# A change to a kernel

A Trainium2 kernel in Tile for eight cores. Each change is traced through the code before it is run; then its result is given, and at the end why.

## The inputs

From the reference program:

~~~python
D_MODEL = 1024
BATCH = 1
SEQ = 256
DEPTH = 2
GRID_W = 64
NA_HEADS = 4
NA_HEAD_DIM = 64
NA_KH = 8
NA_KW = 16
NA_QB = 16
MLA_HEADS = 4
MLA_Q_LORA = 256
MLA_KV_LORA = 128
MLA_NOPE = 64
MLA_ROPE = 32
MLA_V = 64
GQA_HEADS = 8
GQA_KV_HEADS = 2
GQA_HEAD_DIM = 64
N_BRANCHES = 3
FFN_HIDDEN = -(-8 * D_MODEL // (3 * 256)) * 256
Q_BLOCK = 128
ROPE_THETA = 10000.0
AXIAL_THETA = 10000.0
NORM_EPS = 1e-6
N_MOD = 6
kernel_name = "hybrid_na_mla_gqa_encoder"
_drawn_inputs = setup_float32
def setup_float32(seed: int = 0) -> dict:
    key = jax.random.key(0)
    ks = jax.random.split(key, 24)
    f32 = jnp.float32
    def w(k, shape, fan_in):
        return jax.random.normal(k, shape, f32) * fan_in ** -0.5
    def gain(k, shape):
        return 1.0 + 0.02 * jax.random.normal(k, shape, f32)
    L, D = DEPTH, D_MODEL
    return {
        "x": jax.random.normal(ks[0], (BATCH, SEQ, D), f32),
        "c": jax.random.normal(ks[1], (BATCH, D), f32),
        "ada_w": w(ks[2], (L, D, N_MOD * D), D),
        "ada_b": 0.02 * jax.random.normal(ks[3], (L, N_MOD * D), f32),
        "norm_mix_g": gain(ks[4], (L, D)),
        "norm_ffn_g": gain(ks[5], (L, D)),
        "w_in": w(ks[6], (L, D, _in_cols()), D),
        "na_rpb": 0.1 * jax.random.normal(ks[7], (L, NA_HEADS, 2 * NA_KH - 1, 2 * NA_KW - 1), f32),
        "mla_q_norm_g": gain(ks[8], (L, MLA_Q_LORA)),
        "mla_kv_norm_g": gain(ks[9], (L, MLA_KV_LORA)),
        "mla_w_uq": w(ks[10], (L, MLA_Q_LORA, MLA_HEADS * (MLA_NOPE + MLA_ROPE)), MLA_Q_LORA),
        "mla_w_ukv": w(ks[11], (L, MLA_KV_LORA, MLA_HEADS * (MLA_NOPE + MLA_V)), MLA_KV_LORA),
        "gqa_q_norm_g": gain(ks[12], (L, GQA_HEAD_DIM)),
        "gqa_k_norm_g": gain(ks[13], (L, GQA_HEAD_DIM)),
        "w_br_na": w(ks[14], (L, NA_HEADS * NA_HEAD_DIM, D), NA_HEADS * NA_HEAD_DIM),
        "w_br_mla": w(ks[15], (L, MLA_HEADS * MLA_V, D), MLA_HEADS * MLA_V),
        "w_br_gqa": w(ks[16], (L, GQA_HEADS * GQA_HEAD_DIM, D), GQA_HEADS * GQA_HEAD_DIM),
        "w_out": w(ks[17], (L, D, D), D),
        "ffn_w_gate_up": w(ks[18], (L, D, 2 * FFN_HIDDEN), D),
        "ffn_w_down": w(ks[19], (L, FFN_HIDDEN, D), FFN_HIDDEN),
        "final_norm_g": gain(ks[20], (D,)),
    }
def setup_float32(seed=0):
    import zlib
    import numpy as np
    out = dict(_drawn_inputs(seed))
    spreads = {}
    factors = {'norm_mix_g': 6.47,
     'norm_ffn_g': 3.02,
     'na_rpb': 4.574,
     'mla_q_norm_g': 8.0,
     'mla_kv_norm_g': 8.0,
     'gqa_q_norm_g': 8.0,
     'gqa_k_norm_g': 8.0,
     'final_norm_g': 2.969}
    for name, (base, spread) in spreads.items():
        noise = np.random.default_rng([zlib.crc32(name.encode()), seed]).standard_normal(out[name].shape)
        drawn = base * np.exp(spread * noise) if base else spread * noise
        out[name] = __import__('jax').numpy.asarray(drawn.astype(out[name].dtype))
    for name, factor in factors.items():
        out[name] = (out[name] * factor).astype(out[name].dtype)
    return out
def setup_inputs():
    return {k: jnp.asarray(v).astype(jnp.bfloat16) for k, v in setup_float32(0).items()}
~~~

## The kernel

This version passes the check below. Parts that the changes do not touch are left out, as marked.

~~~python
import numpy as np
import ml_dtypes
from concourse import mybir
import concourse.bass as bass
BF = mybir.dt.bfloat16
F16 = mybir.dt.float16
F32 = mybir.dt.float32
ACT = mybir.ActivationFunctionType
ALU = mybir.AluOpType
AX = mybir.AxisListType
ALL8 = ("core_a", "core_b", "hbm")
L, S, D = 2, 256, 1024
FH = 352
EPS = 1e-6
C_F, C_KR, C_KG, C_KN, C_QG, C_QN, C_VG, C_VN = 0, 48, 80, 144, 208, 336, 400, 464
WCOLS = 528
XS = 1.0 / 16
def input_shard_spec():
    return {
        "c": (None, ALL8),
        "ada_w": (None, ALL8, None),
        "w_br_na": (None, None, ALL8),
        "w_br_mla": (None, None, ALL8),
        "w_br_gqa": (None, None, ALL8),
        "w_out": (None, None, ALL8),
        "ffn_w_down": (None, None, ALL8),
    }
def _tables():
# ... lines 29 to 33 left out
    def group(pos):
        ang = (pos[:, None].astype(np.float32) * inv[None, :].astype(np.float32)).astype(np.float64)
        c, s = np.cos(ang), np.sin(ang)
        return np.concatenate([c, c], 1), np.concatenate([-s, s], 1)
# ... lines 38 to 60 left out
    m = np.tile(vflip, (2, 4)).astype(np.float32)
# ... lines 62 to 70 left out
def kernel(tc, ins, outs):
    nc = tc.nc
    ins = {k: v if isinstance(v, bass.AP) else v[:] for k, v in ins.items()}
    pe, dve, act, pool_e, sp = nc.tensor, nc.vector, nc.scalar, nc.gpsimd, nc.sync
# ... lines 75 to 80 left out
    with contextlib.ExitStack() as es:
        cp = es.enter_context(tc.sbuf_pool(name="cp", bufs=1))
        wk = es.enter_context(tc.sbuf_pool(name="wk", bufs=1))
        pp = es.enter_context(tc.psum_pool(name="pp", bufs=1))
        ET = mybir.EngineType
        es.enter_context(tc.manual_schedule(engines={ET.Activation, ET.PE, ET.DVE, ET.Pool, ET.SP}))
        def bank(i, shape, dt=F32, name="bk"):
            return pp.tile(shape, dt, name=name, tag=f"b{i}")
        def dma(out, in_, eng=None):
            in_ = in_ if isinstance(in_, bass.AP) else in_[:]
            (eng or sp).dma_start(out=out, in_=in_)
        def tables(name):
            act.preload_act_table_set(name)
        SILU, LNEXP = "silu_and_others", "natural_log_exp_and_others"
        xn = cp.tile([128, 2, D], BF, name="xn")
        tables(LNEXP)
        dma(xn[:, 0], ins["x"][0][0:128, :], act)
        HC = (118, 117, 117)
        ccol = cp.tile([128, 1], BF, name="ccol")
        dma(ccol[:], ins["c"].rearrange("o d -> d o"))
        ij = cp.tile([128, 2, 128], BF, name="ij")
        dma(ij[:], ij_d[:])
        adap = []
        def load_ada(l, q):
            adap.append(cp.tile([128, 2048], BF, name=f"ada{l}{q}", tag="adap", bufs=5))
            n = 1024 if l + q == 0 else 512
            for o in range(0, 2048, n):
                dma(adap[-1][:, o:o + n], ins["ada_w"][l][:, 2048 * q + o:2048 * q + o + n])
# ... lines 109 to 115 left out
        vec = cp.tile([128, 2, 128], BF, name="vec")
# ... lines 117 to 137 left out
        gr = cp.tile([1, 2, L, 64], BF, name="gr")
        dma(gr[:, 0], ins["gqa_q_norm_g"].unsqueeze(0), pool_e)
        dma(gr[:, 1], ins["gqa_k_norm_g"].unsqueeze(0), pool_e)
        for o_, i_ in vecs:
            dma(o_, i_, pool_e)
        ones = cp.tile([128, 512], BF, name="ones")
        dve.memset(ones[:], 1.0)
        nones = cp.tile([1, 128], BF, name="nones")
        dve.memset(nones[:], -1.0)
        ones32 = cp.tile([128, 128], F32, name="ones32")
        dve.memset(ones32[:], 1.0)
        epst = cp.tile([128, 2], F32, name="epst")
        dve.memset(epst[:, 0:1], EPS)
        dve.memset(epst[:, 1:2], EPS * XS * XS)
        def warm(n, b=7):
            ps = bank(b, [128, 512])
            for _ in range(n):
                pe.matmul(ps[:], lhsT=ones[:, 0:128], rhs=ones[:], start=True, stop=True)
        warm(9)
        ppid = pe.partition_id()
# ... lines 158 to 162 left out
        def load_attn(l, qs, part=("f", "k", "q"), eng=None, hk=hk):
            W = ins["w_in"][l].rearrange("(k p) f -> p k f", p=128)
            if wq[l] is None:
                wq[l] = cp.tile([128, 8, WCOLS], BF, name=f"wq{l}")
# ... lines 167 to 182 left out
        def load_v(l):
            W = ins["w_in"][l].rearrange("(k p) f -> p k f", p=128)
            t2 = ins["w_in"][l][:, 1696:1952].rearrange("(k p) (t f) -> p k t f", p=128, t=2)
            w = wq[l]
            for q in range(1 + l):
                ks = slice(4 * q, 4 * q + 4) if l else slice(0, 8)
                dma(w[:, ks, C_VG:C_VG + 64], t2[:, ks, 1, bass.ds(hk * 64, 64)])
                dma(w[:, ks, C_VN:C_VN + 64], W[:, ks, bass.ds(h * 64 + 512, 64)])
        def load_small(l, eng=None, h=h, hh=hh):
            rb[l] = cp.tile([128, 4, 64], BF, name=f"rb{l}")
            rp = ins["na_rpb"]
            for i in range(2):
                src = bass.AP(rp.tensor, l * 1860 + (5 - i) * 31 - 48,
                              [[465, 4], [62, 2], [1, 64], [31, 4], [1, 64]])
                dma(rb[l][64 * i:64 * i + 64],
                    src[bass.ds(h, 1), bass.ds(hh, 1)].rearrange("a b p r c -> (a b p) r c"), eng)
        def load_lat(l, h=h, eng=None):
            wukv[l] = cp.tile([128, 128], BF, name=f"wukv{l}")
            dma(wukv[l][:], ins["mla_w_ukv"][l][:, bass.ds(h * 128, 128)], eng)
            wuq[l] = cp.tile([128, 2, 96], BF, name=f"wuq{l}")
            wu = ins["mla_w_uq"][l].rearrange("(r a p) f -> a r p f", a=2, p=16)
            for a in range(2):
                dma(wuq[l][:, a], wu[a][:, :, bass.ds(h * 96, 96)], eng)
        def load_gate(l, bs=range(3)):
            if wgt[l] is None:
                wgt[l] = cp.tile([128, 8, 3, 128], BF, name=f"wgt{l}", tag="wgt")
            W = ins["w_in"][l].rearrange("(k p) f -> p k f", p=128)
            for b in bs:
                for q in range(2):
                    ks = slice(4 * q, 4 * q + 4)
                    dma(wgt[l][:, ks, b], W[:, ks, bass.ds(spid * 128 + (1952 + 1024 * b), 128)])
        def load_out(l):
            wbn[l] = cp.tile([128, 4, 128], BF, name=f"wbn{l}")
            dma(wbn[l][0:64], ins["w_br_na"][l].rearrange("(h p) f -> p h f", p=64))
            dma(wbn[l][64:128], ins["w_br_mla"][l].rearrange("(h p) f -> p h f", p=64))
            wbg[l] = cp.tile([128, 4, 128], BF, name=f"wbg{l}")
            wg_ = ins["w_br_gqa"][l].rearrange("(h p) f -> p h f", p=128)
            for q in range(2):
                dma(wbg[l][:, 2 * q:2 * q + 2], wg_[:, 2 * q:2 * q + 2])
            wo[l] = cp.tile([128, 8, 128], BF, name=f"wo{l}")
            w_ = ins["w_out"][l].rearrange("(k p) f -> p k f", p=128)
            for q in range(4):
                dma(wo[l][:, 2 * q:2 * q + 2], w_[:, 2 * q:2 * q + 2])
        def load_gu(l, qs):
            if wgu[l] is None:
                wgu[l] = cp.tile([128, 8, 2, FH], BF, name=f"wgu{l}", tag="wgu")
            W = ins["ffn_w_gate_up"][l].rearrange("(k p) f -> p k f", p=128)
            for gq in qs:
                g, q = gq // 4, gq % 4
                ks = slice(2 * q, 2 * q + 2)
                dma(wgu[l][:, ks, g], W[:, ks, bass.ds(spid * FH + 2816 * g, FH)])
        def load_down(l, qs=(0, 1, 2, 3, None), eng=None):
            if wdn[l] is None:
                wdn[l] = cp.tile([128, 8, 3, 128], BF, name=f"wdn{l}", tag="big3")
            wd = ins["ffn_w_down"][l].rearrange("(r q) f -> r q f", r=8)
            for q in qs:
                if q is None:
                    dma(wdn[l][117:118, :, 0], wd[:, 351:352].rearrange("r n f -> n r f"), eng)
                    continue
                rs_ = slice(2 * q, 2 * q + 2)
                dma(wdn[l][0:117, rs_].rearrange("p r c f -> p r (c f)"),
                    wd[rs_, 0:351].rearrange("r (n c) f -> n r (c f)", c=3), eng)
        nat = cp.tile([128, 2, 160], F32, name="nat")
# ... lines 246 to 249 left out
        load_v(0)
        qpid = pool_e.partition_id()
        q_h = pool_e.snap(qpid // 2)
        q_half = pool_e.snap(qpid % 2)
        q_hh = pool_e.snap(1 - q_half)
        load_lat(0)
        trt = cp.tile([128, 128], F32, name="trt")
        dma(trt[64:128, :], tr_d[bass.ds(half, 1)].rearrange("o p c -> (o p) c"))
        dve.memset(trt[0:64, :], 1.0)
        holds = cp.tile([1, 16], F16, name="holds")
        holds32 = cp.tile([1, 16], F32, name="holds32")
        hold_i = iter(range(16))
        def hold(t):
            i = next(hold_i)
            dma(holds[:, i:i + 1] if t.dtype == F16 else holds32[:, i:i + 1], t)
        load_gate(0, range(1))
        def pair(nm, shape, dt=F16):
            return [cp.tile(shape, dt, name=f"{nm}{l}") for l in range(L)]
        XW = 264
        mod0a = cp.tile([128, 9, 16], F32, name="mod0a")
        mod0b = cp.tile([128, 8, 32], F32, name="mod0b")
        mod1a = cp.tile([128, 8, 16], F32, name="mod1a")
        mod1b = cp.tile([128, 8, 32], F32, name="mod1b")
        both = lambda nm, shape: [cp.tile(shape, F16, name=nm)] * L
        fk = cp.tile([128, 256], F32, name="fk")
        fq = cp.tile([128, 2, 256], F32, name="fq")
# ... lines 276 to 279 left out
        h1 = [cp.tile([128, 8, (XW, 256)[u]], F16, name=f"h1{u}") for u in range(2)]
        sall = [cp.tile([8, 256], F32, name=f"sall{i}") for i in range(3)]
        stok = cp.tile([128, 8, 2], F32, name="stok")
        fin = cp.tile([128, 8, 2, 128], F16, name="fin")
        xo = cp.tile([128, 2, 128], BF, name="xo")
        shared = [mod0a, mod0b, mod1a, mod1b, fk, fq, oall[0], mall[0], xall[0]] + [a[0] for a in aall] + h1 + sall + [stok, fin]
        NS = 27
# ... lines 287 to 289 left out
        def gather(dst, src, pat="R p f -> S p R f"):
            s = cc.sems[next(sem_i)]
            inc = cc.remote_dma_broadcast_einops(dst, src, remote_sem=s, repeat=pat)
            cc.wait_inc(s, inc, acquire=[dst])
        def gather_f(src):
            s = cc.sems[next(sem_i)]
            pat = "R p f -> S (R p) f"
            inc = cc.remote_dma_broadcast_einops(fk[:], src[32:48], remote_sem=s, repeat=pat)
            cc.wait_inc(s, inc, acquire=[fk[:]])
            s = cc.sems[next(sem_i)]
            inc = 0
            for a in range(2):
                inc += cc.remote_dma_broadcast_einops(fq[:, a], src[16 * a:16 * a + 16], remote_sem=s, repeat=pat)
            cc.wait_inc(s, inc, acquire=[fq[:]])
        def bc(ap_, shape):
            return ap_.broadcast_to(shape)
        def stt(out, in0, scalar, in1, op0, op1, eng=None, **kw):
            (eng or dve).scalar_tensor_tensor(out, in0, scalar, in1, op0, op1, **kw)
        flat = lambda a: a.rearrange("p a b -> p (a b)")
        sc = cp.tile([128, 4], F32, name="sc")
        dve.tensor_scalar(sc[:, 0:1], ccol[:], -80.0, None, ALU.max)
        act.activation(sc[:, 1:2], sc[:, 0:1], ACT.Exp, scale=-1.0)
        dve.tensor_scalar(sc[:, 2:3], sc[:, 1:2], 1.0, None, ALU.add)
        dve.reciprocal(sc[:, 2:3], sc[:, 2:3])
        dve.tensor_tensor(sc[:, 3:4], sc[:, 2:3], ccol[:], ALU.mult)
        cs = cp.tile([128, 2], BF, name="cs")
# ... lines 316 to 318 left out
        id32 = cp.tile([128, 128], F32, name="id32")
        dve.tensor_copy(id32[:], ident)
        def mod_mm(ws, b, js=None, ps=None):
            n = 16 * len(ws)
            if ps is None:
                ps = bank(b, [128, n, 2])
            for j in js or range(n):
                pe.matmul(ps[:, j], lhsT=ws[j // 16][:, 128 * (j % 16):128 * (j % 16) + 128], rhs=cs[:],
                          start=True, stop=True)
            return ps
        def mod_send(ps, n, dst):
            m = wk.tile([128, n], F32, name=f"mp{n}")
            dve.tensor_reduce(out=m[:], in_=ps[:], axis=AX.X, op=ALU.add)
            gather(dst if isinstance(dst, bass.AP) else dst[:], m[:])
        mods = pair("mods", [128, 48], F32)
        def mod_sum(src, l, o, n):
            r_ = wk.tile([128, n], F32, name=f"mr{n}")
            dve.tensor_reduce(out=r_[:], in_=src[:].rearrange("p r f -> p f r"), axis=AX.X, op=ALU.add)
            b0 = rows["ada_b"] + 48 * l + o
            dve.tensor_tensor(mods[l][:, o:o + n], r_[:], vt[:, b0:b0 + n], ALU.add)
# ... lines 339 to 341 left out
        ssx = cp.tile([128, 3], F32, name="ssx")
        junk = [wk.tile([128, D], BF, name="junk", tag=("P", "PT")[t]) for t in range(2)]
# ... lines 344 to 352 left out
        lnx = wk.tile([128, 2], F32, name="lnx")
        rt0 = cp.tile([128, 3], F32, name="rt0")
        act.activation(lnx[:], ssx[:, 0:2], ACT.Ln, bias=epst[:, 1:2], scale=XS * XS / D)
        act.activation(rt0[:, 0:2], lnx[:], ACT.Exp, scale=-0.5)
        cosg, sing, wuqg, wukvg, rbm = ([None] * L for _ in range(5))
        g4 = lambda x: x.rearrange("p (g a b) -> p g a b", a=2, b=16)
        def prep_tab(l, b):
            tabs, muls = [], []
            for q in range(2):
# ... lines 362 to 364 left out
                def mm(o_, i_, sg):
                    pe.matmul(o_, lhsT=(ones, nones)[sg][0:1, 0:128], rhs=i_, start=True, stop=True)
                if q == 0:
                    mm(pk[:, :, 0:32], ones[0:1, 0:64].rearrange("o (t c) -> o t c", t=2), 0)
                    for o_, i_ in ((pk[:, :, 32:96], 1), (pq, 0)):
                        mm(o_, bc(gr[:, i_, l].unsqueeze(1), [1, 2, 64]), 0)
                else:
                    for a in range(2):
                        sg = 1 - a
# ... lines 374 to 377 left out
                t_ = cp.tile([128, 320], F32, name=f"tab{l}{q}")
# ... lines 379 to 384 left out
        def prep_w(l, part):
            if part == 0:
                wukvg[l] = cp.tile([128, 128], F32, name=f"wukvg{l}")
                r = rows["mkv"] + l
                pool_e.tensor_scalar(wukvg[l][:], wukv[l][:], vt[:, r:r + 1], None, ALU.mult)
                return
            wuqg[l] = cp.tile([128, 2, 128], F32, name=f"wuqg{l}")
            sc_ = 96.0 ** -0.5
            for k in range(2):
                g = vt[:, rows["mq"] + 2 * l + k:rows["mq"] + 2 * l + k + 1]
                pool_e.tensor_scalar(wuqg[l][:, k, 0:96], wuq[l][:, k], g, sc_, ALU.mult, ALU.mult)
                for p_ in range(2):
                    pool_e.tensor_copy(wuqg[l][:, k, 96 + 16 * p_:112 + 16 * p_],
                                       wuqg[l][:, k, 80 - 16 * p_:96 - 16 * p_])
        def prep_mask(l):
            e = pool_e if l else dve
            rbm[l] = cp.tile([128, 256], BF, name=f"rbm{l}")
            t_ = wk.tile([128, 256], BF, name="rbt")
            mk = lambda i: bc(mask[:, i].unsqueeze(1), [128, 4, 64])
            t3 = t_[:].rearrange("p (r c) -> p r c", r=4)
            e.tensor_tensor(t3, rb[l][:], mk(0), ALU.mult)
            e.tensor_tensor(rbm[l][:].rearrange("p (r c) -> p r c", r=4), t3, mk(1), ALU.add)
        mask = cp.tile([128, 2, 64], BF, name="mask")
        dma(mask[:], mask_d[:, :, 0:64], pool_e)
        load_small(0, pool_e, q_h, q_hh)
        vps = bank(2, [128, 2, 128], BF)
        for i in range(2):
            pe.transpose(vps[:, i], vec[:, i], ident)
        R0 = wk.tile([128, 256], F32, name="Rf", tag="Rf")
        vt = cp.tile([128, 256], F32, name="vt")
        dve.tensor_copy(vt[:], flat(vps[:]))
        b0 = rows["ada_b"]
        dve.tensor_copy(mod0a[:, 8, 0:8], vt[:, b0:b0 + 8])
        dve.tensor_scalar(mod0a[:, 8, 8:16], vt[:, b0 + 8:b0 + 16], 1.0, None, ALU.add)
        dg32 = cp.tile([128, 2, 128], F32, name="dg32")
        for t in range(2):
            pool_e.tensor_scalar(dg32[:, t], id32[:], rt0[:, t:t + 1], None, ALU.mult)
        dve.tensor_copy(rt0[:, 2:3], rt0[:, bass.ds(dhalf, 1)])
        id16 = cp.tile([128, 128], F16, name="id16")
        pool_e.tensor_copy(id16[:], ident)
        tab_mul = prep_tab(0, 6)
        warm(4, 3)
        tab_mul[0]()
        dve.tensor_reduce(out=mods[0][:, 0:16], in_=mod0a[:].rearrange("p r f -> p f r"), axis=AX.X, op=ALU.add)
        A0 = cp.tile([128, 8], F32, name="A0")
        stt(A0[:], mods[0][:, 8:16], XS, vt[:, rows["mix"]:rows["mix"] + 8], ALU.mult, ALU.mult)
        h0 = [cp.tile([128, 8, (XW, 256)[u]], F16, name=f"h0{u}") for u in range(2)]
        sh16 = [cp.tile([128, 8], F16, name=f"sh{l}") for l in range(L)]
        dve.tensor_copy(sh16[0][:], mods[0][:, 0:8])
        tab_mul[1]()
        for j in range(8):
            act.activation(h0[0][:, j, 0:256], xT[j % 4][:, j // 4], ACT.Copy, scale=A0[:, j:j + 1])
            stt(h0[1][:, j], xT[j % 4][:, j // 4], A0[:, j:j + 1], h0[0][:, j, 0:256], ALU.mult, ALU.subtract)
        dve.tensor_scalar(h0[0][:, :, 256:257], mods[0][:, 0:8].unsqueeze(2), 0.5, None, ALU.mult)
        Aown, gown = [[None, None] for _ in range(L)], [[None, None] for _ in range(L)]
        def own_cols_a():
            Aown[1][0] = cp.tile([128, 1], F32, name="Aown10")
            g0 = rows["mix"] + 8
            t_ = wk.tile([128, 8], F32, name="aown")
            stt(t_[:], mods[1][:, 8:16], 1.0, vt[:, g0:g0 + 8], ALU.add, ALU.mult)
            dve.tensor_scalar(Aown[1][0][:], t_[:, bass.ds(dpid, 1)], XS, None, ALU.mult)
        def own_cols(l, i):
            b = 24 * i
            if i == 1:
                Aown[l][i] = cp.tile([128, 1], F32, name=f"Aown{l}{i}")
                g0 = rows[("mix", "ffn")[i]] + 8 * l
                t_ = wk.tile([128, 8], F32, name="aown")
                stt(t_[:], mods[l][:, b + 8:b + 16], 1.0, vt[:, g0:g0 + 8], ALU.add, ALU.mult)
                dve.tensor_scalar(Aown[l][i][:], t_[:, bass.ds(dpid, 1)], XS, None, ALU.mult)
            gown[l][i] = cp.tile([128, 1], F32, name=f"gown{l}{i}")
            dve.tensor_scalar(gown[l][i][:], mods[l][:, b + 16:b + 24][:, bass.ds(dpid, 1)],
                              0.5 if i == 0 else 1.0, None, ALU.mult)
        btok = cp.tile([128, WCOLS], F32, name="btok")
        def attn_bias_rows():
            dve.tensor_copy(sh16[1][:], mods[1][:, 0:8])
            dve.tensor_scalar(h1[0][:, :, 256:257], mods[1][:, 0:8].unsqueeze(2), 0.5, None, ALU.mult)
        def ffn_bias(l):
            dve.tensor_copy(xall[l][:, :, 256:257], mods[l][:, 24:32].unsqueeze(2))
        def attn_bias_tok(l, a, n, b):
            ps = bank(b, [128, n])
            def mm(ks):
                for k in ks:
                    pe.matmul(ps[:], lhsT=bc(sh16[l][:, k:k + 1], [128, 128]), rhs=wq[l][:, k, a:a + n],
                              start=k == 0, stop=k == 7)
            return mm, lambda: (dve.tensor_copy if l else act.copy)(btok[:, a:a + n], ps[:])
        def rstd_mm(sa, b):
            ps = bank(b, [128, 256])
            pe.matmul(ps[:], lhsT=ones32[0:8, :], rhs=sa[:], start=True, stop=True)
            return ps
        def rstd_act(ps):
            l_ = wk.tile([128, 256], F32, name="lnr")
            act.activation(l_[:], ps[:], ACT.Ln, bias=epst[:, 1:2], scale=XS * XS / D)
            r_ = wk.tile([128, 256], F32, name="Rf", tag="Rf")
            act.activation(r_[:], l_[:], ACT.Exp, scale=-0.5)
            return r_
        def rstd_tile(sa, b):
            return rstd_act(rstd_mm(sa, b))
        def rstd_tok(sa, own, b):
            ps = bank(b, [128, 2])
            for t in range(2):
                pe.matmul(ps[:, t:t + 1], lhsT=sa[:, 128 * t:128 * t + 128], rhs=ones32[0:8, 0:1], start=True, stop=True)
            l_ = wk.tile([128, 2], F32, name="lnt")
            act.activation(l_[:], ps[:, 0:2], ACT.Ln, bias=epst[:, 1:2], scale=XS * XS / D)
            r_ = wk.tile([128, 3], F32, name="rtok")
            act.activation(r_[:, 0:2], l_[:], ACT.Exp, scale=-0.5)
            if own:
                dve.tensor_copy(r_[:, 2:3], r_[:, bass.ds(dhalf, 1)])
            return r_
        xres = cp.tile([128, 256], F32, name="xres")
        gfr = cp.tile([128, 128], BF, name="gfr")
        fg = ins["final_norm_g"]
        def attention(l, H, sa):
            w = wq[l]
            own = bass.ds(phalf, 128)
            chunk = [slice(0, 128), slice(128, 256)]
            pc = [bank(2, [128, 208]), bank(3, [128, 208])]
            po = bank(5, [128, 192])
            lhs = lambda u, k, i: H[u][:, k, own] if i == 2 else H[u][:, k, chunk[i]]
            out = (pc[0], pc[1], po)
            cols = (slice(0, 208), slice(0, 208), slice(208, 400))
            lo = ((0, 144), (0, 144), (0, 128))
            order = [(k, i) for k in range(8) for i in range(2)] if l == 0 else [(k, i) for i in range(2) for k in range(8)]
            if l == 0:
                ma, ea = attn_bias_tok(0, 0, 144, 6)
            def hi_mm(k, i):
                pe.matmul(out[i][:], lhsT=lhs(0, k, i), rhs=w[:, k, cols[i]], start=k == 0, stop=False)
            def lo_mm(i, k):
                a, b = lo[i]
                pe.matmul(out[i][:, a:b], lhsT=lhs(1, k, i), rhs=w[:, k, cols[i].start + a:cols[i].start + b],
                          start=False, stop=k == 7)
# ... lines 515 to 518 left out
                if l == 0 and i == 1 and k > 0:
                    lo_mm(0, k - 1)
                    lo_mm(1, k - 1)
            R = None if l else R0
            p_v = None
            def v_mm(t):
                nonlocal p_v
                if p_v is None:
                    p_v = bank(4, [128, 2, 128])
                for k in range(8):
                    pe.matmul(p_v[:, t], lhsT=H[0][:, k, chunk[t]], rhs=w[:, k, C_VG:C_VG + 128],
                              start=k == 0, stop=k == 7)
            if l > 0:
                rt = rstd_tok(sa, True, 4)
                for i in range(2):
                    for k in range(8):
                        lo_mm(i, k)
            else:
                rt = rt0
                lo_mm(0, 7)
                lo_mm(1, 7)
# ... lines 540 to 542 left out
            def ev(out, in_, r, col):
                n = in_.shape[-1]
                stt(out, in_, rt[:, r:r + 1], btok[:, col:col + n], ALU.mult, ALU.add)
            def evs(out, in_, r):
                act.activation(out, in_, ACT.Copy, scale=rt[:, r:r + 1])
            T = wk.tile([128, 320], F32, name="T", tag="T")
            FT = wk.tile([128, 2, 48], F32, name="FT")
            Fs = wk.tile([48, 256], F32, name="Fs")
            K2 = wk.tile([128, 2, 128], F32, name="K2", tag="K2")
            KG = wk.tile([128, 2, 128], F32, name="KG", tag="KG")
            qn = wk.tile([128, 64], F32, name="qn")
            vv = wk.tile([128, 2, 128], F16, name="vv")
            st = wk.tile([128, 8], F32, name="st")
            rs = wk.tile([128, 8], F32, name="rs")
            rs2 = wk.tile([128, 4], F32, name="rs2")
            lnst = wk.tile([128, 8], F32, name="lnst")
            j1 = wk.tile([128, 256], F32, name="j1")
            j2 = wk.tile([128, 64], F32, name="j2")
            ra = wk.tile([128, 320], F32, name="ra", tag="ra")
            rbb = wk.tile([128, 320], F32, name="rbb", tag="rbb")
            v4 = lambda x, a, b: x[:, a:b].rearrange("p (g a b) -> p g a b", a=2, b=16)
            def rope_sin(a, b):
                for q in range(2):
                    pool_e.tensor_tensor(v4(rbb, a, b)[:, :, q], v4(T, a, b)[:, :, 1 - q], v4(sing[l], a, b)[:, :, q],
                                         ALU.mult)
            dve.memset(rs[:, 4:5], 1.0)
            ktmp = wk.tile([128, 2, 64], F32, name="ktmp")
            for t in range(2):
# ... lines 571 to 578 left out
            for t in range(2):
                pe.transpose(p_F[:, t], FT[:, t], id32[:])
            for k in range(6, 8):
                hi_mm(k, 2)
# ... lines 583 to 586 left out
            for t in range(2):
                kg = T[:, 96 * t + 32:96 * t + 96]
                stt(j2[:], kg, 1.0 / 64, kg, ALU.mult, ALU.mult, accum_out=st[:, t:t + 1])
            act.copy(Fs[:], flat(p_F[:]))
            act.activation(lnst[:, 0:2], st[:, 0:2], ACT.Ln, bias=epst[:, 0:1])
            act.activation(rs2[:, 0:2], lnst[:, 0:2], ACT.Exp, scale=-0.5)
            if l == 0:
                eb()
# ... lines 595 to 599 left out
            if l == 0:
# ... lines 601 to 606 left out
                load_gu(0, range(2))
            else:
                hold(Fs[0:1, 0:1])
                load_gate(1, range(1, 3))
# ... lines 611 to 619 left out
            for t in range(2):
                act.activation(KG[:, t].rearrange("p (a b) -> p a b", a=2),
                               bc(ktmp[:, t].unsqueeze(1), [128, 2, 64]), ACT.Copy, scale=rs2[:, t:t + 1])
            ev(qn[:], po[:, 128:192], 2, C_QN)
            ev(T[:, 192:320], po[:, 0:128], 2, C_QG)
            rope_sin(192, 320)
            GW = 257
            pgs = [None] * 3
            def gate_mm(b, ks=range(8)):
                if pgs[b] is None:
                    pgs[b] = bank((1, 7, 4)[b], [128, GW])
                for k in ks:
                    pe.matmul(pgs[b][:], lhsT=wgt[l][:, k, b], rhs=H[0][:, k, 0:GW], start=k == 0, stop=k == 7)
# ... lines 633 to 635 left out
            p_q2 = bank(0, [128, 128])
            cqT, ckvT = fq, fk[:]
            knT = wk.tile([64, 256], F32, name="knT", tag="knT")
            kfT = wk.tile([128, 256], F32, name="kfT", tag="kfT")
            kgT = wk.tile([128, 256], F32, name="kgT", tag="kgT")
            qfT = wk.tile([128, 128], F32, name="qfT")
            qnT = wk.tile([64, 128], F32, name="qnT")
            qgT = wk.tile([128, 128], F32, name="qgT")
            v_mm(0)
            for t in range(2):
                pe.transpose(p_k2[:, t], K2[:, t], id32[:])
            pe.transpose(p_qn[:], qn[:], id32[:])
            pe.matmul(p_s0[:], lhsT=jblk, rhs=rbm[l][:], start=True, stop=False)
            for t in range(2):
                pe.transpose(p_kg[:, t], KG[:, t], id32[:])
            dve.tensor_copy(knT[:], flat(p_k2[0:64]))
            act.mul(qnT[:], p_qn[:], 0.125)
            act.copy(kgT[:], flat(p_kg[:]))
            dve.tensor_tensor(ra[:, 192:320], T[:, 192:320], cosg[l][:, 192:320], ALU.mult)
            for i in range(2):
                qg = T[:, 192 + 64 * i:256 + 64 * i]
                stt(j2[:], qg, 1.0 / 64, qg, ALU.mult, ALU.mult, accum_out=st[:, 6 + i:7 + i])
            qr = wk.tile([128, 128], F32, name="qr")
            dve.tensor_tensor(qr[:], ra[:, 192:320], rbb[:, 192:320], ALU.add)
            act.activation(lnst[:, 6:8], st[:, 6:8], ACT.Ln, bias=epst[:, 0:1])
            act.activation(rs[:, 6:8], lnst[:, 6:8], ACT.Exp, scale=-0.5)
            act.copy(kfT[64:128], flat(p_k2[64:128]))
            pe.matmul(p_s0[:], lhsT=qnT[:], rhs=knT[:], start=False, stop=True)
            pe.transpose(p_q2[:], qr[:], id32[:])
            dve.tensor_copy(qgT[:], p_q2[:])
            sqk = wk.tile([128, 256], F32, name="sqk")
            sqc = wk.tile([128, 2, 128], F32, name="sqc")
            ckvn = wk.tile([128, 256], F32, name="ckvn")
            RK = wk.tile([128, 256], F32, name="RK")
            pool_e.tensor_tensor(sqk[:], ckvT, ckvT, ALU.mult)
            cq_own = cqT[:].rearrange("p a (t c) -> p a t c", t=2)[:, :, bass.ds(q_half, 1)].rearrange("p a t c -> p a (t c)")
            pool_e.tensor_tensor(sqc[:], cq_own, cq_own, ALU.mult)
            p_rk = bank(2, [128, 256])
            pe.matmul(p_rk[:], lhsT=ones32[:], rhs=sqk[:], start=True, stop=True)
            act.activation(RK[:], p_rk[:], ACT.Ln, bias=epst[:, 0:1], scale=1.0 / 128)
            act.activation(RK[:], RK[:], ACT.Exp, scale=-0.5)
            p_s2, p_s3 = bank(3, [128, 256]), bank(6, [128, 256])
            p_s = [p_s0[:], None, p_s2[:], p_s3[:]]
            P = wk.tile([128, 4, 256], F16, name="P", tag="P")
            sums = wk.tile([128, 4], F32, name="sums")
            mx = wk.tile([128, 4], F32, name="mx")
            nb = wk.tile([128, 4], F32, name="nb")
            rsu = wk.tile([128, 4], F32, name="rsu")
            PT = wk.tile([128, 4, 2, 128], F16, name="PT", tag="PT")
            vm = wk.tile([128, 2, 64], F16, name="vm")
            def smax(i):
                rmax(i)
                rexp(i)
            def rmax(i):
                dve.tensor_reduce(out=mx[:, i:i + 1], in_=p_s[i], axis=AX.X, op=ALU.max)
                stt(nb[:, i:i + 1], mx[:, i:i + 1], -1.0, rs[:, 4 + i:5 + i], ALU.mult, ALU.mult)
            def rexp(i):
                act.activation(P[:, i], p_s[i], ACT.Exp, bias=nb[:, i:i + 1], scale=rs[:, 4 + i:5 + i],
                               accum_out=sums[:, i:i + 1])
            smax(0)
            for i in range(2):
                pe.matmul(p_s[2 + i], lhsT=qgT[64 * i:64 * i + 64], rhs=kgT[64 * i:64 * i + 64], start=True, stop=True)
            p_q5 = bank(5, [128, 388])
            p_k, p_q = p_q5[0:64, 0:256], p_q5[:, 256:384]
            pe.matmul(p_k, lhsT=wukvg[l][:, 0:64], rhs=ckvT, start=True, stop=True)
            for i in range(2):
                pe.matmul(p_q, lhsT=wuqg[l][:, i], rhs=cqT[:, i, own], start=i == 0, stop=i == 1)
            for i in range(2):
                pe.matmul(p_q5[:, 384:385], lhsT=sqc[:, i], rhs=ones32[:, 0:1], start=i == 0, stop=i == 1)
            v_mm(1)
            rmax(2)
            rmax(3)
            dve.tensor_tensor(kfT[0:64], p_k, RK[0:64], ALU.mult)
            dve.tensor_tensor(qfT[:], p_q, trt[:], ALU.mult)
            rexp(2)
            rexp(3)
            act.activation(lnst[:, 5:6], p_q5[:, 384:385], ACT.Ln, bias=epst[:, 0:1], scale=1.0 / 256)
            act.activation(rs[:, 5:6], lnst[:, 5:6], ACT.Exp, scale=-0.5)
            pool_e.tensor_tensor(ckvn[:], ckvT, RK[:], ALU.mult)
            p_s1 = bank(0, [128, 256])
            p_s[1] = p_s1[:]
            pe.matmul(p_s1[:], lhsT=qfT[:], rhs=kfT[:], start=True, stop=True)
            p_vmb = bank(7, [128, 132])
            p_vm = p_vmb[:, 0:128].rearrange("p (t c) -> p t c", t=2)
            for t in range(2):
                pe.matmul(p_vm[:, t], lhsT=ckvn[:, 128 * t:128 * t + 128], rhs=wukvg[l][:, 64:128],
                          start=True, stop=True)
            vb = wk.tile([128, 2], F32, name="vb")
            dve.memset(vb[:], 0.0)
            for k in range(8):
                pe.matmul(p_vmb[0:64, 128:129], lhsT=w[:, k, C_VN:C_VN + 64], rhs=sh16[l][:, k:k + 1], start=k == 0, stop=k == 7)
            for k in range(8):
                for a in range(2):
                    pe.matmul(p_vmb[64 * a:64 * a + 64, 129:130], lhsT=w[:, k, C_VG:C_VG + 64], rhs=sh16[l][:, k:k + 1],
                              start=k == 0, stop=k == 7)
            gate_mm(0)
            if l > 0:
                ps_r = rstd_mm(sa, 3)
            else:
                ps_r = bank(3, [128, 256])
                pe.matmul(ps_r[:], lhsT=ones32[:], rhs=flat(dg32[:]), start=True, stop=True)
            p_pt = [bank(b_, [128, 2, 2, 128], F16) for b_ in (2, 6)]
            ppt = {0: p_pt[0][:, 0], 2: p_pt[0][:, 1], 3: p_pt[1][:, 0], 1: p_pt[1][:, 1]}
            def srec(i):
                dve.reciprocal(rsu[:, i:i + 1], sums[:, i:i + 1])
            def snorm(i):
                dve.tensor_scalar(P[:, i], P[:, i], rsu[:, i:i + 1], None, ALU.mult)
                for t in range(2):
                    pe.transpose(ppt[i][:, t], P[:, i, 128 * t:128 * t + 128], id16[:])
            for t in range(2):
                dve.tensor_scalar(vv[:, t], p_v[:, t], rt[:, t:t + 1], None, ALU.mult)
            smax(1)
            act.copy(vm[:], p_vm)
            act.copy(vb[:, 1:2], p_vmb[:, 129:130])
            act.copy(vb[0:64, 0:1], p_vmb[0:64, 128:129])
            if l > 0:
                R = rstd_act(ps_r)
            else:
                act.copy(R0[:], ps_r[:])
            for i in (0, 2, 3):
                srec(i)
                snorm(i)
            srec(1)
            snorm(1)
            gate_mm(1, range(2))
            act.copy(PT[:, 0:4:2], p_pt[0][:])
            dve.tensor_copy(PT[:, 1], ppt[1])
            (dve.tensor_copy if l else act.copy)(PT[:, 3], ppt[3])
            p_o = bank(5, [128, 2, 128])
            V = [lambda t: vv[:, t, 64:128], lambda t: vm[:, t], lambda t: vv[:, t, 0:64], lambda t: vv[:, t, 0:64]]
            for i in (0, 2, 1, 3):
                for t in range(2):
                    pe.matmul(p_o[64 * (i % 2):64 * (i % 2) + 64, i // 2], lhsT=V[i](t), rhs=PT[:, i, t],
                              start=t == 0, stop=t == 1)
            oT = wk.tile([128, 2, 128], F16, name="oT")
            for a in range(2):
                dve.tensor_scalar(oT[:, a], p_o[:, a], vb[:, a:a + 1], None, ALU.add)
            gather(oall[l][:].rearrange("p r a b -> p r (a b)"), flat(oT[:]))
            hold(oT[0:1, 0, 0:1])
            if l == 1:
                load_gu(1, range(6))
            if l == 0:
# ... lines 778 to 781 left out
                for t in range(2):
                    pe.transpose(xps[:, t], xo[:, t], ident)
                dve.tensor_copy(xres[:], flat(xps[:]))
            tables(SILU)
            gate_mm(1, range(2, 8))
            gate_mm(2)
            ps_b = mod_mm(adap[1:3] if l == 0 else adap[4:6], 2)
            gb = wk.tile([128, 3], F32, name="gb")
            out = []
            for b in range(3):
                t_ = wk.tile([128, 256], F32, name=f"gate{b}")
                g_ = wk.tile([128, 256], F32, name="graw", bufs=2)
                dve.tensor_copy(gb[:, b:b + 1], pgs[b][:, 256:257])
                dve.tensor_tensor(g_[:], pgs[b][:, 0:256], R[:], ALU.mult)
                act.activation(t_[:], g_[:], ACT.Tanh, bias=gb[:, b:b + 1], scale=0.5)
                out.append(t_)
            mod_send(ps_b, 32, (mod0b, mod1b)[l])
            return out
        def pre_scale(a, l, i):
            xA = wk.tile([128, 256], F32, name="xA")
            gA = wk.tile([128, 1], F32, name="gA")
            dve.tensor_scalar(xA[:], xres[:], a, None, ALU.mult)
            dve.tensor_scalar(gA[:], gown[l][i][:], a, None, ALU.mult)
            return lambda out, ps: stt(out, ps, gA[:, 0:1], xA[:], ALU.mult, ALU.add)
        def add_res(l, i, ps):
            stt(xres[:], ps, gown[l][i][:, 0:1], xres[:], ALU.mult, ALU.add)
        def squares():
            sq = wk.tile([128, 256], F32, name="sq")
            act.activation(sq[:], xres[:], ACT.Square)
            ps = bank(6, [1, 256])
            pe.matmul(ps[:], lhsT=ones32[:, 0:1], rhs=sq[:], start=True, stop=True)
            row = wk.tile([1, 256], F32, name="ssrow", bufs=2)
            act.copy(row[:], ps[:])
            return row
        H, sa = h0, None
        for l in range(L):
            gt = attention(l, H, sa)
            O = oall[l]
            p_n, p_m, p_g = bank(2, [128, 256]), bank(3, [128, 256]), bank(5, [128, 256])
# ... lines 821 to 826 left out
            for b, p_ in enumerate((p_n, p_m, p_g)):
                m_ = wk.tile([128, 256], F32, name=f"mg{b}", tag=("ckv", "K2", "cq")[b])
                stt(m_[:], gt[b][:], 1.0, p_[:], ALU.add, ALU.mult)
                ms.append(m_)
            m01 = wk.tile([128, 256], F32, name="m01", tag="KG")
            dve.tensor_tensor(m01[:], ms[0][:], ms[1][:], ALU.add)
            mg = wk.tile([128, 256], F16, name="mg")
# ... lines 834 to 837 left out
            if l == 0:
# ... lines 839 to 844 left out
                warm(8)
            else:
                load_gu(1, range(6, 8))
                load_down(1, (0, 1))
# ... lines 849 to 857 left out
            xa = wk.tile([128, 256], F16, name="xa")
# ... lines 859 to 868 left out
            if l == 0:
                load_down(0, eng=act)
            else:
                load_down(1, (2, 3, None), eng=act)
                dma(gfr[:], bass.AP(fg.tensor, fg.offset, [[0, 128], [1, D]])[:, bass.ds(apid * 128, 128)], act)
            if l == 0:
# ... lines 875 to 879 left out
                warm(5)
            else:
                warm(3)
            X = xall[l]
            R = None
            bk = ((0, 1), (2, 5), (0, 1))
            p_d = bank(3, [128, 256])
            for c in range(3):
                n = HC[c]
                pg, pu = bank(bk[c][0], [128, 257]), bank(bk[c][1], [128, 257])
                bgu = wk.tile([128, 2], F32, name="bgu", bufs=3)
                for p_, g in ((pg, 0), (pu, 1)):
                    for k in range(8):
                        pe.matmul(p_[0:n], lhsT=wgu[l][:, k, g, c::3], rhs=X[:, k, 0:257], start=k == 0, stop=k == 7)
                        if k == 5 and R is None:
                            R = rstd_tile(sall[2 * l], 4)
                            tables(SILU)
                tg = wk.tile([128, 256], F32, name="tg", tag=("kfT", "knT", "kgT")[c])
                dve.tensor_copy(bgu[0:n, 0:1], pg[0:n, 256:257])
                dve.tensor_tensor(tg[0:n], pg[0:n, 0:256], R[0:n], ALU.mult)
                sl = wk.tile([128, 256], F32, name="sl", bufs=2)
                act.activation(sl[0:n], tg[0:n], ACT.Silu, bias=bgu[0:n, 0:1])
                tu = wk.tile([128, 256], F32, name="tu", tag=("T", "ra", "rbb")[c])
                dve.tensor_copy(bgu[0:n, 1:2], pu[0:n, 256:257])
                dve.tensor_tensor(tu[0:n], pu[0:n, 0:256], R[0:n], ALU.mult)
                a_ = wk.tile([128, 256], F16, name=f"act{c}")
# ... lines 906 to 915 left out
            def down(c):
                n = HC[c]
                for r in range(8):
                    pe.matmul(p_d[:], lhsT=wdn[l][0:n, r, c], rhs=aall[c][l][0:n, r],
                              start=c == 0 and r == 0, stop=c == 2 and r == 7)
# ... lines 921 to 926 left out
            if l == 0:
                xs = wk.tile([128, 2, 256], F16, name="xs")
# ... lines 929 to 942 left out
                e2()
                H, sa = h1, sall[1]
        xh = wk.tile([128, 256], F16, name="xh")
        stt(xh[:], p_d[:], gown[1][1][:, 0:1], xres[:], ALU.mult, ALU.add)
        p_f = [bank(i, [128, 128], F16) for i in range(2)]
        sst = wk.tile([128, 2], F32, name="sst")
        yf = wk.tile([128, 2, 128], F16, name="yf")
        jf = wk.tile([128, 128], F32, name="jf")
# ... lines 951 to 956 left out
        gather(stok[:], sst[:])
        gather(fin[:].rearrange("p r t f -> p r (t f)"), flat(yf[:]))
        ssum = wk.tile([128, 2], F32, name="ssum")
        dve.tensor_reduce(out=ssum[:], in_=stok[:].rearrange("p r t -> p t r"), axis=AX.X, op=ALU.add)
        rt = wk.tile([128, 2], F32, name="rtf")
        act.activation(ssum[:], ssum[:], ACT.Ln, bias=epst[:, 0:1], scale=1.0 / D)
        act.activation(rt[:], ssum[:], ACT.Exp, scale=-0.5)
        obs = [wk.tile([128, 8, 128], BF, name=f"ob{t}", tag=("P", "PT")[t]) for t in range(2)]
        for t, c in ((0, 0), (0, 4), (1, 0)):
            n = 8 if t else 4
            dve.tensor_scalar(obs[t][:, c:c + n], fin[:, c:c + n, t], rt[:, t:t + 1], None, ALU.mult)
            dma(outs[0][0][128 * t:128 * t + 128, 128 * c:128 * (c + n)],
                obs[t][:, c:c + n].rearrange("p r f -> p (r f)"), act if t else sp)
~~~

## The check

Each version is built for the chip and then run in the instruction-level simulator with its race detector on. The run must end, and the outputs must be finite and agree with the reference within bounds. A version can fail by a data race, a semaphore race, a deadlock, NaN or inf, wrong values, a read of memory that it has not written, or a refusal by the build. The simulator fills memory that was never written with NaN and refuses most reads of bytes that still belong to an earlier tile. Tile gives a tile its slot at its first write; tiles of one tag take their slots in the order in which the code first writes them, while other ready work may be reordered; a deadlock over slots is found when the kernel is built.

## Change 1, to the kernel above

~~~diff
--- before.py
+++ after.py
@@ -416,9 +416,6 @@
         b0 = rows["ada_b"]
         dve.tensor_copy(mod0a[:, 8, 0:8], vt[:, b0:b0 + 8])
         dve.tensor_scalar(mod0a[:, 8, 8:16], vt[:, b0 + 8:b0 + 16], 1.0, None, ALU.add)
-        dg32 = cp.tile([128, 2, 128], F32, name="dg32")
-        for t in range(2):
-            pool_e.tensor_scalar(dg32[:, t], id32[:], rt0[:, t:t + 1], None, ALU.mult)
         dve.tensor_copy(rt0[:, 2:3], rt0[:, bass.ds(dhalf, 1)])
         id16 = cp.tile([128, 128], F16, name="id16")
         pool_e.tensor_copy(id16[:], ident)
@@ -454,6 +451,7 @@
             gown[l][i] = cp.tile([128, 1], F32, name=f"gown{l}{i}")
             dve.tensor_scalar(gown[l][i][:], mods[l][:, b + 16:b + 24][:, bass.ds(dpid, 1)],
                               0.5 if i == 0 else 1.0, None, ALU.mult)
+        dg32 = cp.tile([128, 2, 128], F32, name="dg32")
         btok = cp.tile([128, WCOLS], F32, name="btok")
         def attn_bias_rows():
             dve.tensor_copy(sh16[1][:], mods[1][:, 0:8])
@@ -519,7 +517,6 @@
                 if l == 0 and i == 1 and k > 0:
                     lo_mm(0, k - 1)
                     lo_mm(1, k - 1)
-            R = None if l else R0
             p_v = None
             def v_mm(t):
                 nonlocal p_v
@@ -674,6 +671,7 @@
             pe.matmul(p_rk[:], lhsT=ones32[:], rhs=sqk[:], start=True, stop=True)
             act.activation(RK[:], p_rk[:], ACT.Ln, bias=epst[:, 0:1], scale=1.0 / 128)
             act.activation(RK[:], RK[:], ACT.Exp, scale=-0.5)
+            p_ss = bank(0, [128, 1])
             p_s2, p_s3 = bank(3, [128, 256]), bank(6, [128, 256])
             p_s = [p_s0[:], None, p_s2[:], p_s3[:]]
             P = wk.tile([128, 4, 256], F16, name="P", tag="P")
@@ -693,47 +691,39 @@
                 act.activation(P[:, i], p_s[i], ACT.Exp, bias=nb[:, i:i + 1], scale=rs[:, 4 + i:5 + i],
                                accum_out=sums[:, i:i + 1])
             smax(0)
+            def s_mm(i):
+                pe.matmul(p_s[2 + i], lhsT=qgT[64 * i:64 * i + 64], rhs=kgT[64 * i:64 * i + 64], start=True, stop=True)
+            s_mm(0)
             for i in range(2):
-                pe.matmul(p_s[2 + i], lhsT=qgT[64 * i:64 * i + 64], rhs=kgT[64 * i:64 * i + 64], start=True, stop=True)
-            p_q5 = bank(5, [128, 388])
-            p_k, p_q = p_q5[0:64, 0:256], p_q5[:, 256:384]
+                pe.matmul(p_ss[:], lhsT=sqc[:, i], rhs=ones32[:, 0:1], start=i == 0, stop=i == 1)
+            p_k5, p_q = bank(5, [64, 256]), bank(1, [128, 128])
+            p_k = p_k5[:]
             pe.matmul(p_k, lhsT=wukvg[l][:, 0:64], rhs=ckvT, start=True, stop=True)
             for i in range(2):
-                pe.matmul(p_q, lhsT=wuqg[l][:, i], rhs=cqT[:, i, own], start=i == 0, stop=i == 1)
-            for i in range(2):
-                pe.matmul(p_q5[:, 384:385], lhsT=sqc[:, i], rhs=ones32[:, 0:1], start=i == 0, stop=i == 1)
-            v_mm(1)
+                pe.matmul(p_q[:], lhsT=wuqg[l][:, i], rhs=cqT[:, i, own], start=i == 0, stop=i == 1)
+            s_mm(1)
+            act.activation(lnst[:, 5:6], p_ss[:], ACT.Ln, bias=epst[:, 0:1], scale=1.0 / 256)
+            act.activation(rs[:, 5:6], lnst[:, 5:6], ACT.Exp, scale=-0.5)
             rmax(2)
+            dve.tensor_tensor(kfT[0:64], p_k, RK[0:64], ALU.mult)
+            dve.tensor_tensor(qfT[:], p_q[:], trt[:], ALU.mult)
             rmax(3)
-            dve.tensor_tensor(kfT[0:64], p_k, RK[0:64], ALU.mult)
-            dve.tensor_tensor(qfT[:], p_q, trt[:], ALU.mult)
             rexp(2)
             rexp(3)
-            act.activation(lnst[:, 5:6], p_q5[:, 384:385], ACT.Ln, bias=epst[:, 0:1], scale=1.0 / 256)
-            act.activation(rs[:, 5:6], lnst[:, 5:6], ACT.Exp, scale=-0.5)
             pool_e.tensor_tensor(ckvn[:], ckvT, RK[:], ALU.mult)
+            for t in range(2):
+                pool_e.tensor_scalar(dg32[:, t], id32[:], rt[:, t:t + 1], None, ALU.mult)
             p_s1 = bank(0, [128, 256])
             p_s[1] = p_s1[:]
             pe.matmul(p_s1[:], lhsT=qfT[:], rhs=kfT[:], start=True, stop=True)
-            p_vmb = bank(7, [128, 132])
-            p_vm = p_vmb[:, 0:128].rearrange("p (t c) -> p t c", t=2)
-            for t in range(2):
-                pe.matmul(p_vm[:, t], lhsT=ckvn[:, 128 * t:128 * t + 128], rhs=wukvg[l][:, 64:128],
+            v_mm(1)
+            p_vmb = bank(7, [128, 2, 64])
+            for t in range(2):
+                pe.matmul(p_vmb[:, t], lhsT=ckvn[:, 128 * t:128 * t + 128], rhs=wukvg[l][:, 64:128],
                           start=True, stop=True)
             vb = wk.tile([128, 2], F32, name="vb")
             dve.memset(vb[:], 0.0)
-            for k in range(8):
-                pe.matmul(p_vmb[0:64, 128:129], lhsT=w[:, k, C_VN:C_VN + 64], rhs=sh16[l][:, k:k + 1], start=k == 0, stop=k == 7)
-            for k in range(8):
-                for a in range(2):
-                    pe.matmul(p_vmb[64 * a:64 * a + 64, 129:130], lhsT=w[:, k, C_VG:C_VG + 64], rhs=sh16[l][:, k:k + 1],
-                              start=k == 0, stop=k == 7)
             gate_mm(0)
-            if l > 0:
-                ps_r = rstd_mm(sa, 3)
-            else:
-                ps_r = bank(3, [128, 256])
-                pe.matmul(ps_r[:], lhsT=ones32[:], rhs=flat(dg32[:]), start=True, stop=True)
             p_pt = [bank(b_, [128, 2, 2, 128], F16) for b_ in (2, 6)]
             ppt = {0: p_pt[0][:, 0], 2: p_pt[0][:, 1], 3: p_pt[1][:, 0], 1: p_pt[1][:, 1]}
             def srec(i):
@@ -742,35 +732,44 @@
                 dve.tensor_scalar(P[:, i], P[:, i], rsu[:, i:i + 1], None, ALU.mult)
                 for t in range(2):
                     pe.transpose(ppt[i][:, t], P[:, i, 128 * t:128 * t + 128], id16[:])
-            for t in range(2):
+            def v_ev(t):
                 dve.tensor_scalar(vv[:, t], p_v[:, t], rt[:, t:t + 1], None, ALU.mult)
             smax(1)
-            act.copy(vm[:], p_vm)
-            act.copy(vb[:, 1:2], p_vmb[:, 129:130])
-            act.copy(vb[0:64, 0:1], p_vmb[0:64, 128:129])
-            if l > 0:
-                R = rstd_act(ps_r)
-            else:
-                act.copy(R0[:], ps_r[:])
+            act.copy(vm[:], p_vmb[:])
             for i in (0, 2, 3):
                 srec(i)
                 snorm(i)
+            for t in range(2):
+                v_ev(t)
             srec(1)
             snorm(1)
-            gate_mm(1, range(2))
-            act.copy(PT[:, 0:4:2], p_pt[0][:])
+            p_vb = bank(4, [128, 2])
+            for k in range(8):
+                pe.matmul(p_vb[0:64, 0:1], lhsT=w[:, k, C_VN:C_VN + 64], rhs=sh16[l][:, k:k + 1], start=k == 0, stop=k == 7)
+            for k in range(8):
+                for a in range(2):
+                    pe.matmul(p_vb[64 * a:64 * a + 64, 1:2], lhsT=w[:, k, C_VG:C_VG + 64], rhs=sh16[l][:, k:k + 1],
+                              start=k == 0, stop=k == 7)
+            act.copy(PT[:, 0], ppt[0])
+            dve.tensor_copy(PT[:, 2], ppt[2])
+            act.copy(PT[:, 3], ppt[3])
             dve.tensor_copy(PT[:, 1], ppt[1])
-            (dve.tensor_copy if l else act.copy)(PT[:, 3], ppt[3])
+            act.copy(vb[:, 1:2], p_vb[:, 1:2])
+            act.copy(vb[0:64, 0:1], p_vb[0:64, 0:1])
             p_o = bank(5, [128, 2, 128])
             V = [lambda t: vv[:, t, 64:128], lambda t: vm[:, t], lambda t: vv[:, t, 0:64], lambda t: vv[:, t, 0:64]]
             for i in (0, 2, 1, 3):
                 for t in range(2):
                     pe.matmul(p_o[64 * (i % 2):64 * (i % 2) + 64, i // 2], lhsT=V[i](t), rhs=PT[:, i, t],
                               start=t == 0, stop=t == 1)
+            ps_r = bank(3, [128, 256])
+            pe.matmul(ps_r[:], lhsT=ones32[:], rhs=flat(dg32[:]), start=True, stop=True)
             oT = wk.tile([128, 2, 128], F16, name="oT")
             for a in range(2):
                 dve.tensor_scalar(oT[:, a], p_o[:, a], vb[:, a:a + 1], None, ALU.add)
             gather(oall[l][:].rearrange("p r a b -> p r (a b)"), flat(oT[:]))
+            R = R0
+            dve.tensor_copy(R[:], ps_r[:])
             hold(oT[0:1, 0, 0:1])
             if l == 1:
                 load_gu(1, range(6))
@@ -783,7 +782,7 @@
                     pe.transpose(xps[:, t], xo[:, t], ident)
                 dve.tensor_copy(xres[:], flat(xps[:]))
             tables(SILU)
-            gate_mm(1, range(2, 8))
+            gate_mm(1)
             gate_mm(2)
             ps_b = mod_mm(adap[1:3] if l == 0 else adap[4:6], 2)
             gb = wk.tile([128, 3], F32, name="gb")
~~~

### Trace

1. The diff, hunk by hunk.
 - Hunk 1 removes `dg32` and its two Pool writes from `rt0`.
 - Hunk 2 creates `dg32` (cp, [128,2,128] F32) later, with no write there.
 - Hunk 3 removes `R = None if l else R0`.
 - Hunk 4 adds `p_ss = bank(0, [128, 1])`.
 - Hunk 5 splits bank 5: `p_k5` in bank 5, `p_q` in bank 1, the sum of squares in `p_ss`. It adds `s_mm`, reorders the DVE and ACT work, fills `dg32` on Pool from `rt[:, t:t + 1]`, moves `v_mm(1)`, shrinks `p_vmb` (bank 7), and removes the bias columns and the old `ps_r` matmuls.
 - Hunk 6 moves the `vv` evacuation, adds `p_vb` in bank 4, changes the `PT` copies, issues one `ps_r` matmul (bank 3) after `p_o`, and sets `R = R0` with `dve.tensor_copy(R[:], ps_r[:])` in both layers. The `R = rstd_act(ps_r)` of layer 1 goes.
 - Hunk 7 makes `gate_mm(1)` whole.

2. `dg32` first. Its writers are now `pool_e.tensor_scalar(dg32[:, t], id32[:], rt[:, t:t + 1], ...)`, in each layer. `rt` is `rt0` for l=0, where ACT wrote columns 0:2. For l=1 it is the `r_` of `rstd_tok`, whose columns 0:2 come from the Exp. All operands are SBUF, so Pool may touch them. Both halves are written before `pe.matmul(ps_r[:], lhsT=ones32[:], rhs=flat(dg32[:]))`. The product at column 128t+c is the sum over p of id32[p,c]·rt[p,t], which is rt[c,t] on every partition. That is the token scale that layer 1 formerly got through `rstd_mm(sa, 3)`. The values agree. The second layer's Pool write over the first layer's PE read is a tracked dependency on one tile.

3. Bank 0. Does `p_ss` collide with `p_q2` or `p_s1`? All three carry tag b0 with one slot. `p_q2` is last read by `dve.tensor_copy(qgT[:], p_q2[:])`, written earlier than `smax(0)`. `s_mm(0)`, ahead of `p_ss` on PE, needs `qgT` anyway. `p_ss` is read only by the Ln on ACT, which stands before the first write of `p_s1`. The Ln waits on `sqc` from Pool and the two matmuls, none of which needs `p_s1`. The chain runs forward only.

4. Banks 1 and 5. `p_q` [128,128] is 512 bytes and `p_k5` is 1024 bytes, each within 2 KiB. `p_q` is read by `dve.tensor_tensor(qfT[:], p_q[:], trt[:], ALU.mult)`, and `gate_mm(0)` then takes b1 for `pgs[0]`. PE reaches `gate_mm(0)` after `p_s1`, which already consumed `qfT`, so the read is over. Which earlier tile sits in b1 is in lines left out; the printed earlier reads, such as those of `p_s0`, `p_kg`, `p_qn` and `p_k2`, are all written before `p_q`'s first matmul. In bank 5, `po` is read by `ev(qn...)` and `ev(T...)` long before. `p_o` later waits for the `kfT` multiply. One PSUM tensor input per DVE instruction holds in both multiplies.

5. Reordered scores. `rmax(2)` needs `s_mm(0)` and `rmax(3)` needs `s_mm(1)`, and both matmuls precede them. `rexp(2)` and `rexp(3)` use `rs` columns 6 and 7, set earlier. `smax(1)` uses `rs[:,5:6]`, written by the Exp from `p_ss` before it. Column 5 thus still has its writer. No wait is lost here.

6. Bank 4. `v_mm(0)` and `v_mm(1)` fill `p_v`. `v_ev` reads it for t=0 and t=1 before `srec(1)`. `p_vb` takes b4 next. Its matmuls follow `snorm(1)`'s transposes, and the two `v_ev` need only `p_v` and `rt`, so nothing circles. `gate_mm(2)` takes b4 for `pgs[2]` after the two `act.copy` into `vb`. Could the groups inside `p_vb` spoil each other? Column 0 on partitions 0:64 finishes all eight k first. Column 1 then runs a=0 on quadrants 0 and 1 and a=1 on quadrants 2 and 3, interleaved. The Trainium skill's page "PSUM — Partial Sum Buffer" says that a starting matmul clears only the written bits of the bank on the quadrants that it writes, not data. Column 0 keeps its finished sums. Partitions 64:128 of column 0 are never written and never read: `vb[0:64, 0:1]` takes the lower half, and `dve.memset(vb[:], 0.0)` covers the rest.

7. Bank 7, bank 3 and `PT`. `p_vmb[:]` is [128,2,64], matching `vm`. `gate_mm(1)` takes b7 after `act.copy(vm[:], p_vmb[:])`. `ps_r` takes b3 after `rexp(2)` has read `p_s2`. Layer code after attention takes b3 for `p_m`, after R's copy. `PT` 0 to 3 each get one writer from `ppt`, before the `p_o` matmuls.

8. Now `R`. The tile is `R0 = wk.tile([128, 256], F32, name="Rf", tag="Rf")`. Pool `wk` has `bufs=1`, and no `bufs=` stands on this tile, so tag "Rf" has one slot. The other tile of that tag is in `rstd_act`: `r_ = wk.tile([128, 256], F32, name="Rf", tag="Rf")`. After the change `rstd_act` is still reached through `rstd_tile`, from the FFN line `R = rstd_tile(sall[2 * l], 4)`, in both layers.

9. The sequence of the tag, by hand:
 - Attention l=0: DVE writes `R0`, and three gate multiplies read it. `R0` holds the slot from that first write.
 - FFN l=0, c=0, k=5: `rstd_tile(sall[0], 4)` makes a new tile, call it T1. Its first write is `act.activation(r_[:], l_[:], ACT.Exp, scale=-0.5)`. It needs the slot.
 - Attention l=1: `R = R0`, then `dve.tensor_copy(R[:], ps_r[:])` writes the same `R0` object again, and the gates read it.
 - FFN l=1 makes T2.
 In the version before the change, the order was R0, T1, a fresh tile from `rstd_act(ps_r)`, T2, each dead before the next.

10. Is the slot free at T1's first write? A tile is given up once all its accessors have run, and the accessors of `R0` now include the copy and the three multiplies of layer 1. So T1's Exp waits for layer 1's gate reads. Do those depend on T1? T1 is R in `dve.tensor_tensor(tg[0:n], pg[0:n, 0:256], R[0:n], ALU.mult)` of layer 0, which feeds `sl`, the activations and their gather, `down`, and the layer's output. `H, sa = h1, sall[1]` then drives attention l=1: `rt = rstd_tok(sa, True, 4)`, `dg32`, `ps_r`, and the write to `R0`. They do. The same order also stands on ACT's queue, where T1's Exp is written ahead of layer 1's Tanh.

11. Does anything break that cycle? There is no second buffer, and `R0` is not created anew inside `attention`. The left-out lines 921 to 942 finish the layer but cannot take away the printed layer 1 accesses of `R0` or the printed use of T1. Correctly ordered semaphores would not help, since the missing resource is the slot.

12. Weighing. Banks 0, 1, 3, 4, 5 and 7, `dg32`, the bias columns and the score order all close. The "Rf" tag does not: layer 0's FFN tile waits for a release that needs layer 1's attention, which needs that FFN tile. This holds on every schedule and should be met while slots are assigned, before any value is computed. The forecast is a deadlock found at the build.

Verdict before the run: it deadlocks (chance of passing: 4 in 100).

### Result

The version deadlocked.

~~~text
concourse.bass_interp.DeadlockException: Deadlock detected!
Tile Rf_954 (needed by I-955, InstActivation from kernel.py::476) is waiting for a slot of tag 'Rf' (without tag= or offset=, a tile's tag is its name) of pool 'wk' (bufs=1); all of that tag's slots are held by Rf_288.
Tile bk_1010 (needed by I-1013, InstMatmult from kernel.py::892) is waiting for a slot of tag 'b0' of pool 'pp' (bufs=1); all of that tag's slots are held by bk_941.
If the tiles on a line above must be live at the same time, raise bufs= for their tag or give some of them another tag.
Core 0, ins I-956, InstLoadActFuncSet from kernel.py::93 deadlocked waiting for instruction I-955, InstActivation from kernel.py::476 to start in instruction I-956
Core 0, ins I-969, InstTensorTensor from kernel.py::898 deadlocked waiting for instruction I-955, InstActivation from kernel.py::476 to complete in instruction I-969
Core 0, ins I-971, InstActivation from kernel.py::900 deadlocked waiting for instruction I-969, InstTensorTensor from kernel.py::898 to complete in instruction I-971
Core 0, ins I-971, InstActivation from kernel.py::900 deadlocked waiting for instruction I-956, InstLoadActFuncSet from kernel.py::93 to start in instruction I-971
Core 0, ins I-973, InstTensorCopy from kernel.py::902 deadlocked waiting for instruction I-969, InstTensorTensor from kernel.py::898 to start in instruction I-973
Core 0, ins I-974, InstTensorTensor from kernel.py::903 deadlocked waiting for instruction I-955, InstActivation from kernel.py::476 to complete in instruction I-974
Core 0, ins I-974, InstTensorTensor from kernel.py::903 deadlocked waiting for instruction I-973, InstTensorCopy from kernel.py::902 to start in instruction I-974
Core 0, ins I-976, InstTensorScalarPtr from kernel.py::307 deadlocked waiting for instruction I-971, InstActivation from kernel.py::900 to complete in instruction I-976
[cut]
~~~

## Trying a fix

Steps 8 to 11 found it. `Rf_954`, needed by `I-955` (the `Exp` of `rstd_act`), is T1; `Rf_288`, the holder, is `R0`. The `b0` wait of `bk_1010` follows from it. `R = R0` set it off; layer 1 needs its own tile. The printed part is cut.

~~~diff
--- before.py
+++ after.py
@@ -769,5 +769,5 @@
                 dve.tensor_scalar(oT[:, a], p_o[:, a], vb[:, a:a + 1], None, ALU.add)
             gather(oall[l][:].rearrange("p r a b -> p r (a b)"), flat(oT[:]))
-            R = R0
+            R = wk.tile([128, 256], F32, name="Rf", tag="Rf") if l else R0
             dve.tensor_copy(R[:], ps_r[:])
             hold(oT[0:1, 0, 0:1])
~~~

The first writes on "Rf" become R0, layer 0's FFN tile, layer 1's copy and layer 1's FFN tile, each after the last read of the one before, so the slot passes forward. The tag keeps its size, so no space is added. The risk is a fault the deadlock hid: a bank clash involving left-out lines, or values of the new order. The printed banks close by the trace, so a pass is likely. Chance of passing: 88 in 100.

The patched version passed the check.

The pass confirms that a fresh layer 1 tile on tag "Rf" removes the deadlock and that no second fault stood behind it in the simulator; the patched version was not run on a chip. The patch cures the fault for the check. It gives up only the reuse of `R0` in layer 1 and adds no space. Raising `bufs` of "Rf" to 2 would likely do too, for 1024 more bytes per partition. The other hunks were not tested alone.

## Why change 1 failed

The deciding rule is that a tag with one slot gives it to the next tile only when every accessor of its holder has run, however late in the code the last accessor stands. It comes from the message together with Tile's slot rule.

Before the change, `R0` was written and read in layer 0 only; layer 1 took a fresh tile from `R = rstd_act(ps_r)`.

On a chip. The build stops while the instructions are being ordered, so no program exists and nothing reaches a chip.

The trace in hindsight. The forecast was right. Steps 9 and 10 decided it, and both hold: they order the tiles of the one slot and show that layer 1's uses need the FFN tile.

Step 4 leaves the earlier holder of b1 to left-out lines, and step 11 admits unseen lines of the layer's end. The deadlock messages settle step 11: nothing in those lines broke the cycle. The pass of the patched version settles step 4 for the simulator, along with what steps 2 to 7 say of `dg32`, the banks, the scores and `PT` taken together. The trace named no second fault.

To carry over. When a tile made once outside the layer loop starts being rewritten in a later layer, list every other tile of its tag between its first write and its new last read. The rewritten tile keeps one slot for that whole span, so those of the others that the later rewrite or its reads depend on must fit in the remaining `bufs` minus one slots, where tiles whose lives do not overlap may take turns. With `bufs=1` none is left, and a tile that the later rewrite depends on can never be placed.
